# Query and key norm statistics merged per head, with the key scale row broadcast through a DRAM scratch for most heads

A Trainium2 kernel in Tile, reviewed for correctness before it was run.

## The reference

~~~python
import math
import jax, jax.numpy as jnp
from jax import lax
import numpy as np
D_MODEL = 2048
BATCH = 1
SEQ = 512
DEPTH = 1
MIX_WIDTH = D_MODEL
ATTN_WIDTH = MIX_WIDTH // 2
SSM_WIDTH = MIX_WIDTH - ATTN_WIDTH
ATTN_HEAD_DIM = 128
ATTN_HEADS = ATTN_WIDTH // ATTN_HEAD_DIM
MOBA_BLOCK = 256
MOBA_TOPK = 3
Q_CHUNK = 32
SSM_HEAD_DIM = 64
SSM_HEADS = SSM_WIDTH // SSM_HEAD_DIM
SSM_GROUPS = 2
SSM_HEADS_PER_GROUP = SSM_HEADS // SSM_GROUPS
SSM_STATE = 128
SSM_CONV = 4
SSD_CHUNK = 128
XBC_WIDTH = SSM_WIDTH + 2 * SSM_GROUPS * SSM_STATE
IN_COLS = 3 * ATTN_WIDTH + SSM_WIDTH + XBC_WIDTH + SSM_HEADS
SPLIT_POINTS = (ATTN_WIDTH, 2 * ATTN_WIDTH, 3 * ATTN_WIDTH,
                3 * ATTN_WIDTH + SSM_WIDTH, 3 * ATTN_WIDTH + SSM_WIDTH + XBC_WIDTH)
D_FF = 5632
FFN_CONV = 3
EPS = 1e-6
kernel_name = "hymba_moba_ssd_convglu"
def rms_norm(x, w):
    xf = x.astype(jnp.float32)
    y = xf * lax.rsqrt(jnp.mean(xf * xf, axis=-1, keepdims=True) + EPS)
    return (y * w.astype(jnp.float32)).astype(x.dtype)
def causal_dwconv(u, w, bias):
    k_width = w.shape[0]
    s = u.shape[1]
    up = jnp.pad(u, ((0, 0), (k_width - 1, 0), (0, 0)))
    out = bias + up[:, 0:s] * w[0]
    for j in range(1, k_width):
        out = out + up[:, j:j + s] * w[j]
    return out
def moba_attention(q, k, v):
    b, h, s, dh = q.shape
    nb = -(-s // MOBA_BLOCK)
    pad = nb * MOBA_BLOCK - s
    kb = jnp.pad(k, ((0, 0), (0, 0), (0, pad), (0, 0))).reshape(b, h, nb, MOBA_BLOCK, dh)
    vb = jnp.pad(v, ((0, 0), (0, 0), (0, pad), (0, 0))).reshape(b, h, nb, MOBA_BLOCK, dh)
    k_mean = jnp.mean(kb, axis=3)
    n_sel = min(MOBA_TOPK, nb - 1)
    scale = dh ** -0.5
    blk_ids = jnp.arange(nb, dtype=jnp.int32)
    key_off = jnp.arange(MOBA_BLOCK, dtype=jnp.int32)
    gather_blocks = jax.vmap(jax.vmap(lambda blocks, idx: blocks[idx]))
    nq = s // Q_CHUNK
    q_chunks = q.reshape(b, h, nq, Q_CHUNK, dh).transpose(2, 0, 1, 3, 4)
    def chunk_attend(args):
        qc, c = args
        q_pos = c * Q_CHUNK + jnp.arange(Q_CHUNK, dtype=jnp.int32)
        own = (c * Q_CHUNK) // MOBA_BLOCK
        k_own = lax.dynamic_index_in_dim(kb, own, axis=2, keepdims=False)
        v_own = lax.dynamic_index_in_dim(vb, own, axis=2, keepdims=False)
        k_pos = own * MOBA_BLOCK + key_off
        s_own = jnp.einsum('bhqd,bhkd->bhqk', qc, k_own).astype(jnp.float32) * scale
        s_own = jnp.where(k_pos[None, :] <= q_pos[:, None], s_own, -jnp.inf)
        if n_sel == 0:
            p_own = jax.nn.softmax(s_own, axis=-1).astype(v.dtype)
            return jnp.einsum('bhqk,bhkd->bhqd', p_own, v_own)
        gate = jnp.einsum('bhqd,bhnd->bhqn', qc, k_mean).astype(jnp.float32)
        gate = jnp.where(blk_ids < own, gate, -jnp.inf)
        _, sel = lax.top_k(gate, n_sel)
        valid = sel < own
        k_sel = gather_blocks(kb, sel)
        v_sel = gather_blocks(vb, sel)
        s_sel = jnp.einsum('bhqd,bhqjkd->bhqjk', qc, k_sel).astype(jnp.float32) * scale
        s_sel = jnp.where(valid[..., None], s_sel, -jnp.inf).reshape(b, h, Q_CHUNK, n_sel * MOBA_BLOCK)
        p = jax.nn.softmax(jnp.concatenate([s_sel, s_own], axis=-1), axis=-1).astype(v.dtype)
        p_sel = p[..., :n_sel * MOBA_BLOCK].reshape(b, h, Q_CHUNK, n_sel, MOBA_BLOCK)
        p_own = p[..., n_sel * MOBA_BLOCK:]
        return (jnp.einsum('bhqjk,bhqjkd->bhqd', p_sel, v_sel)
                + jnp.einsum('bhqk,bhkd->bhqd', p_own, v_own))
    out = lax.map(chunk_attend, (q_chunks, jnp.arange(nq, dtype=jnp.int32)))
    return out.transpose(1, 2, 0, 3, 4).reshape(b, h, s, dh)
def ssd_chunked_scan(xs, dt, a, bm, cm):
    b, s, g, r, p = xs.shape
    n = bm.shape[-1]
    nc = s // SSD_CHUNK
    L = SSD_CHUNK
    log_a = (dt * a).reshape(b, nc, L, g, r).transpose(0, 3, 4, 1, 2)
    xdt = (xs * dt[..., None]).reshape(b, nc, L, g, r, p)
    bc = bm.reshape(b, nc, L, g, n)
    cc = cm.reshape(b, nc, L, g, n)
    a_cum = jnp.cumsum(log_a, axis=-1)
    tril = jnp.tril(jnp.ones((L, L), dtype=bool))
    seg = a_cum[..., :, None] - a_cum[..., None, :]
    decay = jnp.where(tril, jnp.exp(jnp.where(tril, seg, 0.0)), 0.0)
    cb = jnp.einsum('bclgn,bcsgn->bgcls', cc, bc)
    y_diag = jnp.einsum('bgrcls,bcsgrp->bclgrp', cb[:, :, None] * decay, xdt)
    decay_to_end = jnp.exp(a_cum[..., -1:] - a_cum)
    chunk_states = jnp.einsum('bclgn,bgrcl,bclgrp->cbgrpn', bc, decay_to_end, xdt)
    chunk_decay = jnp.exp(a_cum[..., -1]).transpose(3, 0, 1, 2)
    def carry_state(h, inputs):
        st, dec = inputs
        return h * dec[..., None, None] + st, h
    h0 = jnp.zeros((b, g, r, p, n), xs.dtype)
    _, h_in = lax.scan(carry_state, h0, (chunk_states, chunk_decay))
    y_off = jnp.einsum('bclgn,cbgrpn,bgrcl->bclgrp', cc, h_in, jnp.exp(a_cum))
    return (y_diag + y_off).reshape(b, s, g, r, p)
def hybrid_layer(x, norm1_w, w_in, q_norm_w, k_norm_w, ssm_conv_w, ssm_conv_b, dt_bias, a_log,
                 d_skip, ssm_norm_w, w_out, norm2_w, w_up, ffn_conv_w, ffn_conv_b, w_down):
    b, s, _ = x.shape
    h = rms_norm(x, norm1_w)
    proj = h @ w_in
    q, k, v, z, xbc, dt_raw = jnp.split(proj, SPLIT_POINTS, axis=-1)
    q = rms_norm(q.reshape(b, s, ATTN_HEADS, ATTN_HEAD_DIM), q_norm_w).transpose(0, 2, 1, 3)
    k = rms_norm(k.reshape(b, s, ATTN_HEADS, ATTN_HEAD_DIM), k_norm_w).transpose(0, 2, 1, 3)
    v = v.reshape(b, s, ATTN_HEADS, ATTN_HEAD_DIM).transpose(0, 2, 1, 3)
    attn = moba_attention(q, k, v).transpose(0, 2, 1, 3).reshape(b, s, ATTN_WIDTH)
    xbc = jax.nn.silu(causal_dwconv(xbc, ssm_conv_w, ssm_conv_b))
    xs, bm, cm = jnp.split(xbc, (SSM_WIDTH, SSM_WIDTH + SSM_GROUPS * SSM_STATE), axis=-1)
    xs = xs.astype(jnp.float32).reshape(b, s, SSM_GROUPS, SSM_HEADS_PER_GROUP, SSM_HEAD_DIM)
    bm = bm.astype(jnp.float32).reshape(b, s, SSM_GROUPS, SSM_STATE)
    cm = cm.astype(jnp.float32).reshape(b, s, SSM_GROUPS, SSM_STATE)
    dt = jax.nn.softplus(dt_raw.astype(jnp.float32) + dt_bias.astype(jnp.float32))
    dt = dt.reshape(b, s, SSM_GROUPS, SSM_HEADS_PER_GROUP)
    a = -jnp.exp(a_log.astype(jnp.float32)).reshape(SSM_GROUPS, SSM_HEADS_PER_GROUP)
    y = ssd_chunked_scan(xs, dt, a, bm, cm)
    y = y + d_skip.astype(jnp.float32).reshape(SSM_GROUPS, SSM_HEADS_PER_GROUP)[:, :, None] * xs
    gate = jax.nn.silu(z.astype(jnp.float32)).reshape(b, s, SSM_GROUPS, SSM_HEADS_PER_GROUP * SSM_HEAD_DIM)
    y = y.reshape(b, s, SSM_GROUPS, SSM_HEADS_PER_GROUP * SSM_HEAD_DIM) * gate
    y = rms_norm(y, ssm_norm_w.reshape(SSM_GROUPS, SSM_HEADS_PER_GROUP * SSM_HEAD_DIM))
    ssm = y.reshape(b, s, SSM_WIDTH).astype(x.dtype)
    x = x + jnp.concatenate([attn, ssm], axis=-1) @ w_out
    h = rms_norm(x, norm2_w)
    u = causal_dwconv(h @ w_up, ffn_conv_w, ffn_conv_b)
    u_gate, u_val = jnp.split(u, 2, axis=-1)
    return x + (jax.nn.silu(u_gate) * u_val) @ w_down
def setup_inputs(seed: int = 0) -> dict:
    key = jax.random.key(seed)
    ks = jax.random.split(key, 17)
    def nrm(k, shape, scale):
        return jax.random.normal(k, shape, jnp.float32) * scale
    x = nrm(ks[0], (BATCH, SEQ, D_MODEL), 1.0)
    norm1_w = 1.0 + nrm(ks[1], (DEPTH, D_MODEL), 0.02)
    w_in = nrm(ks[2], (DEPTH, D_MODEL, IN_COLS), D_MODEL ** -0.5)
    q_norm_w = 1.0 + nrm(ks[3], (DEPTH, ATTN_HEAD_DIM), 0.02)
    k_norm_w = 1.0 + nrm(ks[4], (DEPTH, ATTN_HEAD_DIM), 0.02)
    ssm_conv_w = nrm(ks[5], (DEPTH, SSM_CONV, XBC_WIDTH), SSM_CONV ** -0.5)
    ssm_conv_b = nrm(ks[6], (DEPTH, XBC_WIDTH), 0.02)
    dt0 = jnp.exp(jax.random.uniform(ks[7], (DEPTH, SSM_HEADS), jnp.float32,
                                     minval=math.log(1e-3), maxval=math.log(1e-1)))
    dt_bias = dt0 + jnp.log(-jnp.expm1(-dt0))
    a_log = jnp.log(jax.random.uniform(ks[8], (DEPTH, SSM_HEADS), jnp.float32, minval=1.0, maxval=16.0))
    d_skip = 1.0 + nrm(ks[9], (DEPTH, SSM_HEADS), 0.1)
    ssm_norm_w = 1.0 + nrm(ks[10], (DEPTH, SSM_WIDTH), 0.02)
    w_out = nrm(ks[11], (DEPTH, MIX_WIDTH, D_MODEL), MIX_WIDTH ** -0.5)
    norm2_w = 1.0 + nrm(ks[12], (DEPTH, D_MODEL), 0.02)
    w_up = nrm(ks[13], (DEPTH, D_MODEL, 2 * D_FF), D_MODEL ** -0.5)
    ffn_conv_w = nrm(ks[14], (DEPTH, FFN_CONV, 2 * D_FF), FFN_CONV ** -0.5)
    ffn_conv_b = nrm(ks[15], (DEPTH, 2 * D_FF), 0.02)
    w_down = nrm(ks[16], (DEPTH, D_FF, D_MODEL), D_FF ** -0.5)
    return {"x": x, "norm1_w": norm1_w, "w_in": w_in, "q_norm_w": q_norm_w, "k_norm_w": k_norm_w,
            "ssm_conv_w": ssm_conv_w, "ssm_conv_b": ssm_conv_b, "dt_bias": dt_bias, "a_log": a_log,
            "d_skip": d_skip, "ssm_norm_w": ssm_norm_w, "w_out": w_out, "norm2_w": norm2_w,
            "w_up": w_up, "ffn_conv_w": ffn_conv_w, "ffn_conv_b": ffn_conv_b, "w_down": w_down}
def reference(x, norm1_w, w_in, q_norm_w, k_norm_w, ssm_conv_w, ssm_conv_b, dt_bias, a_log,
              d_skip, ssm_norm_w, w_out, norm2_w, w_up, ffn_conv_w, ffn_conv_b, w_down):
    for i in range(DEPTH):
        x = hybrid_layer(x, norm1_w[i], w_in[i], q_norm_w[i], k_norm_w[i], ssm_conv_w[i],
                         ssm_conv_b[i], dt_bias[i], a_log[i], d_skip[i], ssm_norm_w[i], w_out[i],
                         norm2_w[i], w_up[i], ffn_conv_w[i], ffn_conv_b[i], w_down[i])
    return x
_drawn_inputs = setup_inputs
def setup_inputs(seed=0):
    import zlib
    import numpy as np
    out = dict(_drawn_inputs(seed))
    spreads = {}
    factors = {'norm1_w': 2.95,
     'q_norm_w': 8.0,
     'k_norm_w': 8.0,
     'ssm_conv_b': 3.015,
     'ssm_norm_w': 4.67,
     'norm2_w': 4.558,
     'ffn_conv_b': 4.542,
     'd_skip': 24.324}
    for name, (base, spread) in spreads.items():
        noise = np.random.default_rng([zlib.crc32(name.encode()), seed]).standard_normal(out[name].shape)
        drawn = base * np.exp(spread * noise) if base else spread * noise
        out[name] = __import__('jax').numpy.asarray(drawn.astype(out[name].dtype))
    for name, factor in factors.items():
        out[name] = (out[name] * factor).astype(out[name].dtype)
    return out
~~~

## The kernel before

This version passed the check below.

Parts that the change does not touch are left out, as marked.

~~~python
import math
from contextlib import ExitStack
import concourse.bass as bass
import concourse.tile as tile
from concourse import mybir
from concourse._compat import with_exitstack
import concourse._compat as _compat
def _warn_once_fixed(msg, *args, **kwargs):
    kwargs.pop("level", None)
    pass
_compat.warn_once_per_call_stack = _warn_once_fixed
_compat.log.warn_once_per_call_stack = _warn_once_fixed
try:
    import concourse.bass as _b
    _b.log.warn_once_per_call_stack = _warn_once_fixed
except Exception:
    pass
F32 = mybir.dt.float32
F32R = mybir.dt.float32r
BF = mybir.dt.bfloat16
AF = mybir.ActivationFunctionType
OP = mybir.AluOpType
AX = mybir.AxisListType
D = 2048
S = 512
NK = D // 128
DH = 128
NH = 8
FF = 5632
NF = FF // 128
EPS = 1e-6
NEG = -1e30
# ... lines 33 to 37 left out
NPC = _n
_PC["fcw"], _PC["fcb"], NPF = 0, 264, 352
OT = [x for j in range(8) for x in (j, j + 8)]
PASSES = [(0, 7), (7, 8), (15, 7)]
KT1, KT3, K11, KT2, K21, K22, KT4 = range(7)
PLACE = [4, 5, 0, 6, 2, 3, 7]
KIND = {"P5": KT1, "P7": KT3, "P1": K11, "P6": KT2, "P2": K21, "P3": K22, "P4": KT4}
def plan():
    L = []
    def fm(c0):
        L.extend(("fm", c0, h) for h in range(2))
    XB = 4096
# ... lines 50 to 52 left out
    def pair(p):
        h = 2 * p
        fm(h * DH), fm(1024 + h * DH), fm(h * DH + DH)
        L.extend(("v", p, k) for k in range(0, NK, 4))
        fm(1024 + h * DH + DH)
    pair(0), pair(1)
    for i in range(4):
# ... lines 60 to 64 left out
OK_ORDER = list(range(8, 16)) + list(range(8))
def layout(x, norm1_w, w_in, q_norm_w, k_norm_w, ssm_conv_w, ssm_conv_b, dt_bias, a_log,
# ... lines 67 to 70 left out
    W = w_in[0].reshape(NK, 128, -1)
# ... lines 72 to 103 left out
    put("sw", ssm_norm_w[0].reshape(8, 128).T)
    put("qw", q_norm_w[0][:, None])
    put("kw", k_norm_w[0][:, None])
    for n, a in (("dtb", dt_bias), ("alog", a_log), ("dskip", d_skip)):
        put(n, np.broadcast_to(a[0][None], (128, 16)))
    put("scw", ssm_conv_w[0].reshape(4, 12, 128).transpose(2, 1, 0).reshape(128, 48))
    put("scb", ssm_conv_b[0].reshape(12, 128).T)
    put("fcw", ffn_conv_w[0].reshape(3, 88, 128).transpose(2, 1, 0).reshape(128, 264), pf)
    put("fcb", ffn_conv_b[0].reshape(88, 128).T, pf)
    return {"xT": xT, "wi": wi, "wz": wz, "wo": wo, "wu": wu, **{"wd%d" % p: c(w) for p, w in enumerate(wds)}, "pp": pp, "pf": pf}
class Paced:
    def __init__(self, eng, key, clk):
        self.eng, self.key, self.clk = eng, key, clk
    def cost(self, name, out, args):
        n = 1
        for d in out.shape[1:]:
            n *= d
        if self.key == "pe":
            if name == "transpose":
                return 0.11
# ... lines 124 to 133 left out
    def __getattr__(self, name):
        fn = getattr(self.eng, name)
        def call(out, *args, **kw):
            c = self.clk
            t = c[self.key]
            if c["last"][0] != self.key and self.key != "pe":
                t = max(t, c["last"][1])
            c[self.key] = t + self.cost(name, out, args)
# ... lines 142 to 145 left out
def body(ctx, tc, xT, wi, wz, wo, wu, wd0, wd1, wd2, pp, pf, outT, dbg={}):
    nc = tc.nc
    clk = {"pe": 0.0, "act": 0.0, "dve": 0.0, "pool": 0.0, "last": ("pe", 0.0)}
    V, A_, T, G = (Paced(e, k, clk) for e, k in
                   ((nc.vector, "dve"), (nc.scalar, "act"), (nc.tensor, "pe"), (nc.gpsimd, "pool")))
    spaces = iter(range(100))
    consts = ctx.enter_context(tc.tile_pool(name="consts", bufs=1))
    pstack = ExitStack()
    psum = pstack.enter_context(tc.tile_pool(name="psum", bufs=4, space=bass.MemoryType.PSUM))
    dram = ctx.enter_context(tc.tile_pool(name="scratch", bufs=1, space=bass.MemoryType.DRAM))
    ab, cw, work, pre = ExitStack(), ExitStack(), ExitStack(), ExitStack()
    wpool = ab.enter_context(tc.tile_pool(name="w", bufs=3))
    def space(pool, n):
        pool.tile([128, n // 4], F32, name="space%d" % next(spaces), bufs=1)
    abp = ab.enter_context(tc.tile_pool(name="ab", bufs=1))
    cpool = cw.enter_context(tc.tile_pool(name="c", bufs=1, side="right"))
    wk = work.enter_context(tc.tile_pool(name="work", bufs=1, side="right"))
    ctx.enter_context(tc.manual_schedule())
    def acc_tile():
        return psum.tile([128, 512], F32, name="acc", bufs=5)
    def sm_tile():
        return psum.tile([128, 512], F32, name="sm", bufs=3)
    RW = 1024
    WT, BEHIND_256 = 640, 112
    BEHIND = 2.5
# ... lines 171 to 181 left out
    def issue_dma(upto):
        while state["dma"] <= min(upto, len(raw_q) - 1):
            ci = state["dma"]
            src, width = raw_q[ci]
            r = wpool.tile([128, RW], F32, name="raw")
            if ci == 0:
                nc.sync.dma_start(r[:, :512], src[:, :512])
                nc.sync.dma_start(r[:, 512:width], src[:, 512:])
            else:
                nc.sync.dma_start(r[:, :width], src)
            raws[ci] = r
            state["dma"] += 1
    def issue_split(upto):
        while state["split"] <= min(upto, len(pieces) - 1):
            i = state["split"]
            ci, o, w, _ = pieces[i]
            issue_dma(ci)
            c = getattr(pieces[i][3], "at", 0)
            h = wpool.tile([128, WT], F32R, name="hi")[:, c:c + w]
            l = wpool.tile([128, WT], F32R, name="lo")[:, c:c + w]
            src = raws[ci][:, o:o + w]
            clk["last"] = ("pe", clk["pe"])
            A_.activation(h, src, AF.Copy)
            V.tensor_tensor(l, src, h.bitcast(F32), op=OP.subtract)
            his[i] = (h, l)
            ready[i] = clk["dve"]
            state["split"] += 1
    def dump(n, ap):
        if n in dbg:
            nc.sync.dma_start(dbg[n], ap)
    A = [abp.tile([128, S], F32R, name=f"A{k}") for k in range(NK)]
    B = [abp.tile([128, S], F32R, name=f"B{k}") for k in range(NK)]
    C = [cpool.tile([128, S], F32, name=f"C{k}") for k in range(NK)]
    par = consts.tile([128, NPC], F32, name="par")
    identf = consts.tile([128, 128], F32, name="identf")
    identb = consts.tile([128, 128], BF, name="identb")
    tri = consts.tile([128, 128], F32, name="tri")
    ones = consts.tile([128, 128], F32, name="ones")
    maskb = consts.tile([128, 256], BF, name="maskb")
    rbc = consts.tile([128, S], F32, name="rbc")
    rstd = consts.tile([128, 4], F32, name="rstd")
    epsms = consts.tile([128, 4], F32, name="epsms")
    nhalf = consts.tile([128, 8], F32, name="nhalf")
    ebase = consts.tile([128, 1], F32, name="ebase")
    ea_log = consts.tile([128, 16], F32, name="ea_log")
    def pc(name, i=0, n=1):
        o = _PC[name] + i
        return (p2["par"] if name[0] == "f" else par)[:, o:o + n]
    def make_consts():
        G.memset(ones, 1.0)
        G.memset(nhalf, -0.5)
        G.memset(ebase, math.e)
        G.memset(tri, 1.0)
        G.memset(identf, 1.0)
        G.affine_select(tri, tri, pattern=[[1, 128]], base=0, channel_multiplier=-1,
                        compare_op=OP.is_ge, fill=0.0)
        G.affine_select(identf, identf, pattern=[[1, 128]], base=0, channel_multiplier=-1,
                        compare_op=OP.is_equal, fill=0.0)
        V.tensor_copy(identb, identf)
        V.tensor_tensor(maskb[:, :128], tri, identf, op=OP.subtract)
        V.tensor_scalar(maskb[:, :128], maskb[:, :128], NEG, None, op0=OP.mult)
        V.memset(maskb[:, 128:], NEG)
    def stat_mm(ssq, p=None):
        p = sm_tile() if p is None else p
        for t in range(4):
            T.matmul(p[:, t:t + 1], ssq[:, t * 128:(t + 1) * 128], ones[:, 0:1], start=True, stop=True)
        V.tensor_scalar(rstd, p[:, 0:4], 1.0 / D, EPS, op0=OP.mult, op1=OP.add)
    def stat_bc(p=None):
        p = sm_tile() if p is None else p
        for t in range(4):
            T.transpose(p[:, t * 128:(t + 1) * 128], rstd[:, t:t + 1].to_broadcast([128, 128]), identf)
        A_.activation(rbc, p, AF.Copy)
    def g_norm1(ssq):
        yield
        stat_mm(ssq)
        V.tensor_scalar(epsms, rstd, EPS, None, op0=OP.mult)
        G.tensor_tensor(rstd, rstd, nhalf[:, 0:4], op=OP.pow)
        G.tensor_tensor(ea_log, ebase.to_broadcast([128, 16]), pc("alog", 0, 16), op=OP.pow)
        yield
        stat_bc()
        st["n1"] = True
    def tmp():
        return wk.tile([128, 516], F32, name="t", bufs=5)
    u_t = wk.tile([128, 516], F32, name="u")
    st = {}
    gens = []
    def spawn(g, urgent=False):
        step([g, 0.0, urgent, 0])
    def step(e):
        clk["last"] = ("pe", clk["pe"])
        old = clk["pe"], clk["act"], clk["dve"], clk["pool"]
        e[3] = 0
        try:
            say = next(e[0])
        except StopIteration:
            if e in gens:
                gens.remove(e)
            return
        if old != (clk["pe"], clk["act"], clk["dve"], clk["pool"]):
            e[1] = max(clk[k] for k in ("pe", "act", "dve", "pool") if k != "pool" or clk[k] != old[3]) + 0.3
        if e not in gens:
            e[2] = e[2] or say == "soon"
            gens.append(e)
        elif say == "soon":
            e[2] = True
        elif say == "later":
            e[2] = False
    def advance(force=False):
        for e in list(gens):
            e[3] += 1
            ready_ = clk["pe"] >= e[1]
            if force or (e[2] and (ready_ or e[3] > 1)) or \
                    (ready_ and max(clk["act"], clk["dve"]) < clk["pe"] + BEHIND):
                step(e)
    locks = set()
    def lock(n):
        while n in locks:
            yield
        locks.add(n)
    def ssm_group(g):
        return dict(xs=wk.tile([128, 4, 512], F32, name="xs"),
                    Bf=wk.tile([128, S], F32, name="Bf"), Bt=wk.tile([128, 4, 128], F32, name="Bt"),
                    Cf=wk.tile([128, S], F32, name="Cf"), sz=wk.tile([128, 4, 512], F32, name="sz"))
    def g_conv(acc, ci, sg, kind, fi):
        V.tensor_tensor(u_t[:, 3:515], acc, rbc, op=OP.mult)
        t = tmp()
        A_.activation(t[:, :S], u_t[:, 3:515], AF.Identity, bias=pc("scb", ci), scale=pc("scw", ci * 4 + 3))
        for j in range(3):
# ... lines 310 to 312 left out
        if kind == "xs":
            s = tmp()[:, :S]
        else:
            s = sg[kind]
# ... lines 317 to 319 left out
        if kind == "Cf":
            return
        p = sm_tile()
        for c in range(4):
            T.transpose(p[:, c * 128:(c + 1) * 128], s[:, c * 128:(c + 1) * 128], identf)
        dst = sg["xs"][:, :, fi * 128:(fi + 1) * 128] if kind == "xs" else sg["Bt"]
        A_.activation(dst, p.rearrange("p (c f) -> p c f", c=4), AF.Copy)
    dtr = wk.tile([128, 4, 16], F32, name="dtr")
    loga = wk.tile([128, 4, 16], F32, name="loga")
    def g_dt():
# ... lines 330 to 332 left out
        xde = wk.tile([128, 512], F32, name="xde")
        na, e, s, s2, q = (xde[:, i * 64:(i + 1) * 64] for i in range(5))
        V.scalar_tensor_tensor(na, d, -1.0, d, op0=OP.mult, op1=OP.min)
        G.tensor_tensor(e, ebase.to_broadcast([128, 64]), na, op=OP.pow)
        for _ in range(4):
            yield
        V.tensor_scalar(s, e, 2.0, None, op0=OP.add)
        V.reciprocal(s, s)
        V.tensor_tensor(s, e, s, op=OP.mult)
        V.tensor_tensor(s2, s, s, op=OP.mult)
        V.tensor_scalar(q, s2, 1.0 / 17, None, op0=OP.mult)
        for n in (15, 13, 11, 9, 7, 5, 3):
            V.scalar_tensor_tensor(q, q, 1.0 / n, s2, op0=OP.add, op1=OP.mult)
        V.scalar_tensor_tensor(q, q, 1.0, s, op0=OP.add, op1=OP.mult)
        V.tensor_scalar(d, d, 0.0, None, op0=OP.max)
        V.scalar_tensor_tensor(d, q, 2.0, d, op0=OP.mult, op1=OP.add)
        V.scalar_tensor_tensor(loga, dtr, -1.0, ea_log[:, None, :].to_broadcast([128, 4, 16]),
                               op0=OP.mult, op1=OP.mult)
        st["dt"] = True
    def g_ssm(g, sg):
        while "dt" not in st or "sz%d" % g not in st:
            yield
        hs = slice(g * 8, g * 8 + 8)
        acs = wk.tile([128, 4, 8], F32, name="acs")
        ex = wk.tile([128, 3, 4, 8], F32, name="ex")
        la = wk.tile([128, 4, 8], F32, name="la")
        V.tensor_copy(la, loga[:, :, hs])
        yield
        p = sm_tile()
        for i, m in enumerate((tri, ones)):
            T.matmul(p[:, i * 32:(i + 1) * 32], m, la.rearrange("p a b -> p (a b)"), start=True, stop=True)
        fl = lambda i: ex[:, i].rearrange("p a b -> p (a b)")
# ... lines 365 to 369 left out
        h = wk.tile([128, 512], F32, name="h")
        yield
        pr = sm_tile()
        T.transpose(pr[:32, :128], acs.rearrange("p a b -> p (a b)"), identf)
        row = wk.tile([32, 128], F32, name="row")
        V.tensor_copy(row, pr[:32, :128])
        drow = dram.tile([4, 8, 128], F32, name="drow%d" % g)
        nc.sync.dma_start(drow.rearrange("a b c -> (a b) c"), row)
        pb = sm_tile()
        for c in range(4):
            cs = slice(c * 128, (c + 1) * 128)
            T.matmul(pb[:, cs], sg["Bf"][:, cs], sg["Cf"][:, cs], start=True, stop=True)
        cbm = sg["Bf"].rearrange("p (a b) -> p a b", a=4)
        V.tensor_tensor(cbm, pb.rearrange("p (a b) -> p a b", a=4), tri[:, None, :].to_broadcast([128, 4, 128]),
                        op=OP.mult)
        bc = lambda x: x[:, :, None].to_broadcast([128, 8, 64])
        hv = lambda x: x.rearrange("p (a b) -> p a b", a=8)
        for c in range(4):
            cs = slice(c * 128, (c + 1) * 128)
            E = [wk.tile([128, 4, 128], F32, name="E", bufs=2) for _ in range(2)]
            for i in range(2):
                nc.sync.dma_start(E[i], drow[c:c + 1, 4 * i:4 * i + 4, :].to_broadcast([128, 4, 128]))
            yield
            yield
# ... lines 394 to 399 left out
            xdt = wk.tile([128, 512], F32, name="xdt")
            xde = wk.tile([128, 512], F32, name="xde")
            V.tensor_tensor(hv(xdt), hv(sg["xs"][:, c, :]), bc(dtr[:, c, hs]), op=OP.mult)
            for i in range(2):
                V.tensor_tensor(E[i], E[i], cbm[:, c:c + 1, :].to_broadcast([128, 4, 128]), op=OP.mult)
            if c < 3:
                V.tensor_tensor(hv(xde), hv(xdt), bc(ex[:, 1, c, :]), op=OP.mult)
            yield
            yield
            pd = sm_tile()
            for hh in range(8):
                T.matmul(pd[:, hh * 64:(hh + 1) * 64], E[hh // 4][:, hh % 4, :],
                         xdt[:, hh * 64:(hh + 1) * 64], start=True, stop=True)
            y = wk.tile([128, 512], F32, name="y")
            V.tensor_tensor(hv(y), hv(sg["xs"][:, c, :]), bc(pc("dskip", g * 8, 8)), op=OP.mult)
            V.tensor_tensor(y, y, pd, op=OP.add)
            if c > 0:
                po = sm_tile()
                T.matmul(po, sg["Cf"][:, cs], h, start=True, stop=True)
                t = tmp()[:, :S]
                V.tensor_tensor(hv(t), hv(po), bc(ex[:, 0, c, :]), op=OP.mult)
                V.tensor_tensor(y, y, t, op=OP.add)
            if c < 3:
                ps = sm_tile()
                T.matmul(ps, sg["Bt"][:, c, :], xde, start=True, stop=True)
                if c == 0:
                    A_.activation(h, ps, AF.Copy)
                else:
                    V.tensor_tensor(hv(h), hv(h), bc(ex[:, 2, c, :]), op=OP.mult)
                    V.tensor_tensor(h, h, ps, op=OP.add)
            yield
            V.tensor_tensor(y, y, sg["sz"][:, c, :], op=OP.mult)
            t = tmp()[:, :S]
            ss = wk.tile([128, 1], F32, name="ss", bufs=2)
            A_.activation(t, y, AF.Square, accum_out=ss)
            V.tensor_scalar(ss, ss, 1.0 / 512, EPS, op0=OP.mult, op1=OP.add)
            G.tensor_tensor(ss, ss, nhalf[:, 0:1], op=OP.pow)
            V.tensor_scalar(y, y, ss, None, op0=OP.mult)
            yield
            yield
            pt = sm_tile()
            for f in range(4):
                T.transpose(pt[:, f * 128:(f + 1) * 128], y[:, f * 128:(f + 1) * 128], identf)
            for f in range(4):
                i = g * 4 + f
                A_.activation(C[8 + i][:, cs], pt[:, f * 128:(f + 1) * 128], AF.Copy, scale=pc("sw", i))
        st["ssm%d" % g] = True
    def g_q(acc, hd):
        qh = wk.tile([128, S], F32R, name="qh", bufs=2)
        ql = wk.tile([128, S], F32R, name="ql", bufs=2)
        A_.activation(qh, acc, AF.Copy, scale=pc("qw"))
        V.scalar_tensor_tensor(ql, acc, pc("qw"), qh.bitcast(F32), op0=OP.mult, op1=OP.subtract)
        sq = tmp()[:, :S]
        A_.activation(sq, acc, AF.Square)
        hd["q"] = (qh, ql)
        yield "soon"
        scq = wk.tile([128, 4], F32, name="scq", bufs=3)
        p = sm_tile()
        for t in range(4):
            T.matmul(p[:, t:t + 1], sq[:, t * 128:(t + 1) * 128], ones[:, 0:1], start=True, stop=True)
        V.scalar_tensor_tensor(scq, p[:, 0:4], 1.0 / DH, epsms, op0=OP.mult, op1=OP.add)
        G.tensor_tensor(scq, scq, nhalf[:, 0:4], op=OP.pow)
        V.tensor_scalar(scq, scq, DH ** -0.5, None, op0=OP.mult)
        hd["scq"] = scq
    def g_head(acc, hd):
        kt = wk.tile([128, S], F32, name="kt")
        A_.activation(kt, acc, AF.Copy, scale=pc("kw"))
        sq = tmp()[:, :S]
        A_.activation(sq, acc, AF.Square)
        yield "soon"
        rk = wk.tile([128, 4], F32, name="rk", bufs=2)
        p = sm_tile()
        for t in range(4):
            T.matmul(p[:, t:t + 1], sq[:, t * 128:(t + 1) * 128], ones[:, 0:1], start=True, stop=True)
        V.scalar_tensor_tensor(rk, p[:, 0:4], 1.0 / DH, epsms, op0=OP.mult, op1=OP.add)
        G.tensor_tensor(rk, rk, nhalf[:, 0:4], op=OP.pow)
        yield "later"
        yield from lock("kh")
        p = sm_tile()
        for t in range(4):
            T.transpose(p[:, t * 128:(t + 1) * 128], rk[:, t:t + 1].to_broadcast([128, 128]), identf)
        kh = wk.tile([128, S], F32R, name="kh")
        kl = wk.tile([128, S], F32R, name="kl")
        V.tensor_tensor(kt, kt, p, op=OP.mult)
        A_.activation(kh, kt, AF.Copy)
        V.tensor_tensor(kl, kt, kh.bitcast(F32), op=OP.subtract)
        qh, ql = hd["q"]
        for half in range(2):
            yield
            w = 256 * (half + 1)
            nb_ = half + 1
            Pt = [wk.tile([128, 512], F32, name="P", bufs=2) for _ in range(nb_)]
            def pv(i):
                return Pt[i][:, :w] if half else Pt[0][:, i * 256:(i + 1) * 256]
            ps = [sm_tile() for _ in range(nb_)]
            def sv(i):
                return ps[i][:, :w] if half else ps[0][:, i * 256:(i + 1) * 256]
            mx = wk.tile([128, 2], F32, name="mx", bufs=2)
            sm = wk.tile([128, 2], F32, name="sum", bufs=2)
            nb = wk.tile([128, 2], F32, name="nb", bufs=2)
            for i in range(2):
                qs = slice((2 * half + i) * 128, (2 * half + i + 1) * 128)
                T.matmul(sv(i), qh[:, qs], kh[:, :w], start=True, stop=False)
                T.matmul(sv(i), qh[:, qs], kl[:, :w], start=False, stop=False)
                T.matmul(sv(i), ql[:, qs], kh[:, :w], start=False, stop=False)
                o = w - 256 + 128 * i
                T.matmul(sv(i)[:, o:], identb, maskb[:, :w - o], start=False, stop=True)
                if half:
                    V.reduce_max(mx[:, i:i + 1], sv(i), axis=AX.X)
            if not half:
                V.reduce_max(mx, ps[0].rearrange("p (a b) -> p a b", a=2), axis=AX.X)
            V.scalar_tensor_tensor(nb, mx, -1.0, hd["scq"][:, 2 * half:2 * half + 2], op0=OP.mult, op1=OP.mult)
            for i in range(2):
                t = 2 * half + i
                A_.activation(pv(i), sv(i), AF.Exp, bias=nb[:, i:i + 1], scale=hd["scq"][:, t:t + 1],
                              accum_out=sm[:, i:i + 1])
            V.reciprocal(sm, sm)
            for i in range(2):
                V.tensor_scalar(pv(i), pv(i), sm[:, i:i + 1], None, op0=OP.mult)
            if half:
                locks.discard("kh")
            yield
            yield from lock("PT")
            ph = wk.tile([128, 4, 256], F32R, name="PTh")
            pl = wk.tile([128, 4, 256], F32R, name="PTl")
            for b2 in range(nb_):
                p = sm_tile()
                for b in range(2):
                    for i in range(2):
                        T.transpose(p[:, b * 256 + i * 128:b * 256 + (i + 1) * 128],
                                    pv(i)[:, (2 * b2 + b) * 128:(2 * b2 + b + 1) * 128], identf)
                hv = ph[:, 2 * b2:2 * b2 + 2, :].rearrange("p a b -> p (a b)")
                A_.activation(hv, p, AF.Copy)
                V.tensor_tensor(pl[:, 2 * b2:2 * b2 + 2, :].rearrange("p a b -> p (a b)"), p,
                                hv.bitcast(F32), op=OP.subtract)
            yield
            while "v" not in hd["pair"]:
                yield
            vh, vl = hd["pair"]["v"]
            po = sm_tile()
            hc = slice((hd["i"] % 2) * 128, (hd["i"] % 2) * 128 + 128)
            nkb = 2 * nb_
            for b in range(nkb):
# ... lines 543 to 545 left out
            locks.discard("PT")
            A_.activation(C[hd["i"]][:, half * 256:(half + 1) * 256], po[:, :256], AF.Copy)
        st["head%d" % hd["i"]] = True
    def mm3(out, ah, al, bh, bl, first, last):
        T.matmul(out, ah, bh, start=first, stop=False)
        T.matmul(out, ah, bl, start=False, stop=False)
        T.matmul(out, al, bh, start=False, stop=last)
    def fm_uses(R, k0, nks, nk_tot, box, done):
# ... lines 554 to 567 left out
        return uses
    def wide_use(R, k, box, done, pre=None):
        def use(h, l):
            if pre is not None:
                pre(k)
            if k == 0:
# ... lines 574 to 600 left out
    XR = lambda k: (A[k], B[k])
    ssq_box = {}
    def load_x(k):
        t = tmp()[:, :S]
        nc.sync.dma_start(t, xT[k])
        ssq_box[k] = t
# ... lines 607 to 610 left out
    def sq_x(k):
        t = ssq_box.pop(k)
        if k == 0:
            ssq_box["s"] = wk.tile([128, S], F32, name="y")
            A_.activation(ssq_box["s"], t, AF.Square)
        else:
            A_.activation(t, t, AF.Square)
            V.tensor_tensor(ssq_box["s"], ssq_box["s"], t, op=OP.add)
    sgs = {}
# ... lines 620 to 629 left out
    def conv_done(g, kind, ci, fi=0):
# ... lines 631 to 634 left out
        return done
    def wide(done, srcs, R, pre=None, tok=False):
        box = {}
        for k in range(0, NK, 2):
# ... lines 639 to 650 left out
    def g_first():
        while "n1" not in st:
            yield
        for t in range(4):
# ... lines 655 to 665 left out
    def z0_done(half):
        def done(t, acc):
            sz = sgs[0]["sz"]
            if half == 0:
                V.scalar_tensor_tensor(dtr[:, t, :], acc[:, 248:264], rstd[:, t:t + 1], pc("dtb", 0, 16),
                                       op0=OP.mult, op1=OP.add)
                A_.activation(sz[:, t, 0:248], acc[:, 0:248], AF.Silu, scale=rstd[:, t:t + 1])
                if t == 3:
                    spawn(g_dt())
            else:
                A_.activation(sz[:, t, 248:512], acc[:, 0:264], AF.Silu, scale=rstd[:, t:t + 1])
                if t == 3:
                    st["sz0"] = True
# ... lines 679 to 684 left out
    def add_pair(p):
# ... lines 686 to 691 left out
        def v_done(t, acc):
            if t == 0:
                vb["v"] = (wk.tile([128, 4, 256], F32R, name="vh"), wk.tile([128, 4, 256], F32R, name="vl"))
            vh, vl = vb["v"]
            A_.activation(vh[:, t, :], acc[:, :256], AF.Copy, scale=rstd[:, t:t + 1])
            V.scalar_tensor_tensor(vl[:, t, :], acc[:, :256], rstd[:, t:t + 1], vh[:, t, :].bitcast(F32),
                                   op0=OP.mult, op1=OP.subtract)
            if t == 3:
# ... lines 700 to 710 left out
    def z1_done(t, acc):
        A_.activation(sgs[1]["sz"][:, t, :], acc, AF.Silu, scale=rstd[:, t:t + 1])
        if t == 3:
            st["sz1"] = True
# ... lines 715 to 718 left out
    def split_mix(i):
        k = OK_ORDER[i]
        name = "ssm%d" % ((k - 8) // 4) if k >= 8 else "head%d" % k
        while name not in st:
            advance(True)
        dump("mix%d" % k, C[k])
# ... lines 725 to 727 left out
    def phase2():
        while gens:
            advance(True)
        work.close()
        cw.close()
        p2["cmb"] = ctx.enter_context(tc.tile_pool(name="cmb", bufs=1, side="right"))
        p2["kinds"] = [None] * 7
        for t in (KT1, KT3, K11, KT2, K21):
            p2["kinds"][t] = cmb_tile(t)
        p2["pool"] = work.enter_context(tc.tile_pool(name="work2", bufs=1, side="right"))
        p2["pre"] = pre.enter_context(tc.tile_pool(name="pre", bufs=1, side="right"))
        p2["ssq"] = rbc
    def cmb_tile(t):
        pool = p2["cmb"] if t < K22 else p2["cmbl"]
        return pool.tile([128, 2, 8, 256], F32R, name="cmb%d" % t)
    x2d = [dram.tile([128, 2, S], F32, name="x2d%d" % j) for j in range(NK // 2)]
    xd = dram.tile([128, 8, 2, 256], F32, name="xd")
    xin = {}
    def load_xin(i):
        xin[i] = p2["pool"].tile([128, S], F32, name="xin", bufs=4)
        nc.sync.dma_start(xin[i], xT[OT[i]])
    def sums(E, g, part=None):
        if part != 1:
            E.tensor_tensor(g[:, 4:6, :], g[:, 1:4:2, :], g[:, 0:2, :], op=OP.subtract)
# ... lines 752 to 754 left out
    def square(t, i):
        if i == 0:
            A_.activation(p2["ssq"], t, AF.Square)
        else:
            q = p2["pool"].tile([128, S], F32, name="sq")
            A_.activation(q, t, AF.Square)
            V.tensor_tensor(p2["ssq"], p2["ssq"], q, op=OP.add)
    def g_x2(acc, i):
# ... lines 763 to 769 left out
        if i % 2 == 0:
            p2["g%d" % (i // 2)] = p2["pool"].tile([128, 8, 256], F32, name="gx", bufs=2)
# ... lines 772 to 799 left out
        if i == NK - 1:
            q = box["ps"].tile([128, 512], F32, name="y")
            A_.activation(q, t, AF.Square)
            yield
            V.tensor_tensor(p2["ssq"], p2["ssq"], q, op=OP.add)
# ... lines 805 to 809 left out
    MR = lambda k: (A[k], B[k])
# ... lines 811 to 818 left out
    def early_split(x, src):
        h, l = (p2["pre"].tile([128, 1024], F32R, name=n + x) for n in ("hi", "lo"))
# ... lines 821 to 823 left out
    def early_sum():
        pre_op["s"] = p2["pre"].tile([128, 1024], F32, name="sum0")
# ... lines 826 to 834 left out
    make_consts()
    A_.activation(nhalf[:, 7:8], nhalf[:, 7:8], AF.Copy)
    warm = psum.tile([128, 512], F32, name="acc", bufs=5)
    for _ in range(10):
        T.matmul(warm[:, :128], ones, ones, start=True, stop=True)
    V.memset(u_t[:, 0:3], 0.0)
    prep_x(0)
# ... lines 842 to 850 left out
    for j in range(NK):
        mix_at.setdefault(j - (3 if j < 14 else 2), []).append(j)
    for i, (ci, o, w, use) in enumerate(pieces):
        issue_dma(ci + 3)
        clk["pe"] = max(clk["pe"], ready.get(i, 0.0))
        use(*his.pop(i))
        issue_split(i + 3)
# ... lines 858 to 866 left out
        advance()
    while gens:
        advance(True)
    ab.close()
    ve, se, pe, po, sy = nc.vector, nc.scalar, nc.tensor, nc.gpsimd, nc.sync
    lp = ctx.enter_context(tc.tile_pool(name="w2", bufs=1, reuse_waits="tile"))
    p2["cmbl"] = lp
    def side_tile(pool, shape, name, bufs=1):
        return pool.tile([128] + shape, F32, name=name, bufs=bufs)
    groups = []
    up_kinds = p2["kinds"]
    for i in range(NF):
        groups.append(dict(ph="up", i=i, n=8, kinds=up_kinds,
                           src={"11": wu[4 * i], "12": wu[4 * i + 1], "21": wu[4 * i + 2], "22": wu[4 * i + 3]}))
    for p, (f, n) in enumerate(PASSES):
        kinds = [None] * 7
        for m in range(NK // 2):
            w = (wd0, wd1, wd2)[p][m]
# ... lines 885 to 892 left out
    ENTRY = "P5x P3o P1x P4o P6x P5y P2x P1y P7x P6y P2y P3x P7y P4x P3y"
    CYCLE = "P5x P4o P1x P5y P6x P1y P2x P6y P7x P2y P3x P7y P4x P3y"
    EXIT = "P5x P4o P1x P5y P6x P1y P7x P6y P3x P2x P4x P7y P2y"
    LAST = "P5x P3o P1x P4o P6x P5y P2x P1y P7x P6y P3x P7y P4x P3y P2y P4y"
    ORDER = {NF - 2: ENTRY, NF: CYCLE, NF + 2: EXIT, NF + 6: ENTRY, NF + 8: CYCLE, NF + 10: EXIT,
# ... lines 898 to 901 left out
    gi = 1
    while gi < len(groups):
        order = ORDER.get(gi, "P5x P3o P1x P4o P6x P2x P7x")
        for w in order.split():
# ... lines 906 to 909 left out
    def load(gi, name):
        if name == "21":
            r = lp.tile([128, 1024], F32, name="rawb", bufs=2)
        else:
            r = lp.tile([128, 1024], F32, name="rawa", bufs=4)
        sy.dma_start(r[:, :cols(gi)], groups[gi]["src"][name[:2]])
        raw[gi, name] = r
    def add(gi, name):
# ... lines 918 to 922 left out
        if name == "s1":
            chain[gi] = box["ps"].tile([128, 1024], F32, name="s", bufs=2)
# ... lines 925 to 935 left out
    SOURCE = {"P1": "11", "P2": "12", "P4": "22b", "P7": "21"}
    def split(k):
# ... lines 938 to 942 left out
        h = lp.tile([128, 1024], F32R, name="hi2", bufs=3)
        se.activation(h[:, :n], src[:, :n], AF.Copy)
        parts[k] = (h, src)
    def split_lo(k):
# ... lines 947 to 950 left out
        l = lp.tile([128, 1024], F32R, name="lo2", bufs=2)
# ... lines 952 to 975 left out
    gd = [dram.tile([128, n, 8, 256], F32, name="gd%d" % p) for p, (f, n) in enumerate(PASSES)]
# ... lines 977 to 1001 left out
    def down_pool():
        up_stack.close()
        box["pool"] = ctx.enter_context(tc.tile_pool(name="down", bufs=1, side="right", reuse_waits="tile"))
# ... lines 1005 to 1018 left out
    def twin(kinds, n):
        box["twin"] = lp.tile([128, 8, 256], F32R, name="twin")
# ... lines 1021 to 1026 left out
    def x_split(n):
# ... lines 1028 to 1036 left out
        if n == 3:
            space(lp, 64)
            twin(up_kinds, 8)
    for n, slot in enumerate((3, 4, 5, 6)):
        at(slot, x_split, n)
    box = {}
    DEPOSIT = lambda g: g["p"] < 2 or g["m"] < 3
# ... lines 1044 to 1115 left out
    def down_acc(gi):
# ... lines 1117 to 1124 left out
        if not DEPOSIT(g):
            sy.dma_start(a, x2d[m])
    for gi, g in enumerate(groups):
        if g["ph"] == "down":
            p5 = pos[gi, "P5"]
            at(p5 - (1 if DEPOSIT(g) else 6), down_acc, gi, where=after)
    up_stack = ExitStack()
    def start_up():
        pre.close()
        work.close()
        box["pool"] = up_stack.enter_context(tc.tile_pool(name="up", bufs=1, side="right", reuse_waits="tile"))
        box["depth"] = 3
        for n in ("ug0", "uv0", "ug1", "uv1"):
            box[n] = box["pool"].tile([128, 516], F32, name=n)
            ve.memset(box[n][:, 0:2], 0.0)
        x_load(1), x_load(2)
    at(4, lambda: stat_mm(p2["ssq"], box["ps"].tile([128, 512], F32, name="y")))
    at(5, lambda: G.tensor_tensor(rstd, rstd, nhalf[:, 0:4], op=OP.pow))
    at(6, lambda: stat_bc(box["ps"].tile([128, 512], F32, name="y")))
    def run(slot, where=events):
# ... lines 1145 to 1153 left out
    for n in range(2):
        po.memset(lp.tile([128, 1024], F32, name="rawa", bufs=4)[:, :1], 0.0)
    for name in ("12", "11", "21"):
        load(0, name)
    p2["s2"] = lp.tile([128, 1024], F32, name="acc_s", bufs=2)
    p2["par"] = lp.tile([128, NPF], F32, name="par2")
# ... lines 1160 to 1169 left out
    box["ps"] = ctx.enter_context(tc.tile_pool(name="psum2", bufs=2, space=bass.MemoryType.PSUM,
                                               reuse_waits="tile"))
    ve.memset(box["ps"].tile([128, 512], F32, name="x")[:, :1], 0.0)
# ... lines 1173 to 1180 left out
    for k, (gi, x) in enumerate(items):
        g = groups[gi]
        if x == "P5" and gi or k == 0:
            g["X"] = box["ps"].tile([128, 512], F32, name="x")
        if x == "P2":
            g["Y"] = box["ps"].tile([128, 512], F32, name="y")
# ... lines 1187 to 1191 left out
        if x == "P3" and (gi in (1, 2, 4, 15, 30) or gi >= NF and g["m"] in (1, 2, 4)):
            tw = box["twin"]
            for a, b, last in ((h, bk[:, 1], False), (h, tw, False), (l, tw, True)):
                for q in range(n):
                    pe.matmul(out, a[:, q * 128:(q + 1) * 128], b[:, q, :], start=False,
                              stop=last and q == n - 1, skip_group_check=True)
            (up_after if g["ph"] == "up" else down_after)(g, x)
            step_slot(k)
            continue
        for part in ((range(n - 1), range(n - 1, n)) if k < 4 else (range(n),)):
            for q in part:
                w = h[:, q * 128:(q + 1) * 128]
                pe.matmul(out, w, bk[:, 0, q, :], start=fresh and q == 0, stop=False, skip_group_check=True)
                pe.matmul(out, w, bk[:, 1, q, :], start=False, stop=False, skip_group_check=True)
            for q in part:
                pe.matmul(out, l[:, q * 128:(q + 1) * 128], bk[:, 0, q, :], start=False, stop=q == n - 1,
                          skip_group_check=True)
        if k == 0:
# ... lines 1210 to 1218 left out
_DRAM = ["xT", "wi", "wz", "wo", "wu", "wd0", "wd1", "wd2", "pp", "pf"]
def kernel(**inputs):
    import numpy as _np
    import concourse.bacc as _bacc
    import concourse.tile as _tile
    from concourse.bass_utils import run_bass_kernel_spmd as _run
    nc = _bacc.Bacc("TRN2", target_bir_lowering=False, num_devices=1, dynamic_dma_scratch_size=1024)
    arrays = layout(**{k: _np.asarray(v) for k, v in inputs.items()})
    args = [nc.dram_tensor(n, arrays[n].shape, mybir.dt.from_np(arrays[n].dtype), kind="ExternalInput").ap()
            for n in _DRAM]
    args.append(nc.dram_tensor("outT", (NK, 128, S), F32, kind="ExternalOutput").ap())
# ... lines 1230 to 1232 left out
    y = r.results[0]["outT"].reshape(D, S)
    return _np.ascontiguousarray(y.T)[None]
~~~

## The change

The query and key RMS statistics of a head are computed together in `g_head`: eight one-column matmuls into one PSUM tile, one add of `eps8`, and one power on GpSimd. The softmax factor is folded in, using a ones column with `EPS * DH` for q and a `1/DH` column with `EPS` for k. For heads 0 to 5 the key scale is spread over all partitions by two GpSimd-queue DMAs through a DRAM tile, which takes four PE transposes and a PSUM slot off the busy engines. The last two heads keep the transposes because the DMA latency could not be hidden at the tail.

~~~diff
--- before.py
+++ after.py
@@ -219,9 +219,10 @@
     ones = consts.tile([128, 128], F32, name="ones")
     maskb = consts.tile([128, 256], BF, name="maskb")
     rbc = consts.tile([128, S], F32, name="rbc")
     rstd = consts.tile([128, 4], F32, name="rstd")
-    epsms = consts.tile([128, 4], F32, name="epsms")
+    eps8 = consts.tile([128, 8], F32, name="eps8")
+    statc = consts.tile([128, 2], F32, name="statc")
     nhalf = consts.tile([128, 8], F32, name="nhalf")
     ebase = consts.tile([128, 1], F32, name="ebase")
     ea_log = consts.tile([128, 16], F32, name="ea_log")
     def pc(name, i=0, n=1):
@@ -230,8 +231,10 @@
     def make_consts():
         G.memset(ones, 1.0)
         G.memset(nhalf, -0.5)
         G.memset(ebase, math.e)
+        G.memset(statc[:, 0:1], 1.0)
+        G.memset(statc[:, 1:2], 1.0 / DH)
         G.memset(tri, 1.0)
         G.memset(identf, 1.0)
         G.affine_select(tri, tri, pattern=[[1, 128]], base=0, channel_multiplier=-1,
                         compare_op=OP.is_ge, fill=0.0)
@@ -253,9 +256,10 @@
         A_.activation(rbc, p, AF.Copy)
     def g_norm1(ssq):
         yield
         stat_mm(ssq)
-        V.tensor_scalar(epsms, rstd, EPS, None, op0=OP.mult)
+        V.tensor_scalar(eps8[:, 0:4], rstd, EPS * DH, None, op0=OP.mult)
+        V.tensor_scalar(eps8[:, 4:8], rstd, EPS, None, op0=OP.mult)
         G.tensor_tensor(rstd, rstd, nhalf[:, 0:4], op=OP.pow)
         G.tensor_tensor(ea_log, ebase.to_broadcast([128, 16]), pc("alog", 0, 16), op=OP.pow)
         yield
         stat_bc()
@@ -444,41 +448,47 @@
                 i = g * 4 + f
                 A_.activation(C[8 + i][:, cs], pt[:, f * 128:(f + 1) * 128], AF.Copy, scale=pc("sw", i))
         st["ssm%d" % g] = True
     def g_q(acc, hd):
-        qh = wk.tile([128, S], F32R, name="qh", bufs=2)
-        ql = wk.tile([128, S], F32R, name="ql", bufs=2)
+        qh = wk.tile([128, S], F32R, name="qh", bufs=3)
+        ql = wk.tile([128, S], F32R, name="ql", bufs=3)
         A_.activation(qh, acc, AF.Copy, scale=pc("qw"))
         V.scalar_tensor_tensor(ql, acc, pc("qw"), qh.bitcast(F32), op0=OP.mult, op1=OP.subtract)
-        sq = tmp()[:, :S]
-        A_.activation(sq, acc, AF.Square)
+        hd["sq"] = wk.tile([128, S], F32, name="sqq")
+        A_.activation(hd["sq"], acc, AF.Square)
         hd["q"] = (qh, ql)
-        yield "soon"
-        scq = wk.tile([128, 4], F32, name="scq", bufs=3)
-        p = sm_tile()
-        for t in range(4):
-            T.matmul(p[:, t:t + 1], sq[:, t * 128:(t + 1) * 128], ones[:, 0:1], start=True, stop=True)
-        V.scalar_tensor_tensor(scq, p[:, 0:4], 1.0 / DH, epsms, op0=OP.mult, op1=OP.add)
-        G.tensor_tensor(scq, scq, nhalf[:, 0:4], op=OP.pow)
-        V.tensor_scalar(scq, scq, DH ** -0.5, None, op0=OP.mult)
-        hd["scq"] = scq
+        yield
     def g_head(acc, hd):
         kt = wk.tile([128, S], F32, name="kt")
         A_.activation(kt, acc, AF.Copy, scale=pc("kw"))
         sq = tmp()[:, :S]
         A_.activation(sq, acc, AF.Square)
         yield "soon"
-        rk = wk.tile([128, 4], F32, name="rk", bufs=2)
+        rs = wk.tile([128, 8], F32, name="rs", bufs=3)
         p = sm_tile()
-        for t in range(4):
-            T.matmul(p[:, t:t + 1], sq[:, t * 128:(t + 1) * 128], ones[:, 0:1], start=True, stop=True)
-        V.scalar_tensor_tensor(rk, p[:, 0:4], 1.0 / DH, epsms, op0=OP.mult, op1=OP.add)
-        G.tensor_tensor(rk, rk, nhalf[:, 0:4], op=OP.pow)
-        yield "later"
-        yield from lock("kh")
-        p = sm_tile()
-        for t in range(4):
-            T.transpose(p[:, t * 128:(t + 1) * 128], rk[:, t:t + 1].to_broadcast([128, 128]), identf)
+        for i, x in enumerate((hd["sq"], sq)):
+            for t in range(4):
+                T.matmul(p[:, 4 * i + t:4 * i + t + 1], x[:, t * 128:(t + 1) * 128], statc[:, i:i + 1],
+                         start=True, stop=True)
+        V.tensor_tensor(rs, p[:, 0:8], eps8, op=OP.add)
+        G.tensor_tensor(rs, rs, nhalf, op=OP.pow)
+        hd["scq"], rk = rs[:, 0:4], rs[:, 4:8]
+        if hd["i"] < 6:
+            rkd = dram.tile([4, 128], F32, name="rkd%d" % hd["i"])
+            p = wk.tile([128, S], F32, name="rkb")
+            nc.gpsimd.dma_start(rkd.rearrange("a b -> b a"), rk)
+            nc.gpsimd.dma_start(p, rkd.rearrange("a b -> (a b)")[None, :].to_broadcast([128, S]))
+            due = clk["pe"] + 9.0
+            yield "later"
+            while clk["pe"] < due:
+                yield
+            yield from lock("kh")
+        else:
+            yield "later"
+            yield from lock("kh")
+            p = sm_tile()
+            for t in range(4):
+                T.transpose(p[:, t * 128:(t + 1) * 128], rk[:, t:t + 1].to_broadcast([128, 128]), identf)
         kh = wk.tile([128, S], F32R, name="kh")
         kl = wk.tile([128, S], F32R, name="kl")
         V.tensor_tensor(kt, kt, p, op=OP.mult)
         A_.activation(kh, kt, AF.Copy)
~~~

## The check

The check is the build for the chip, then a run in the instruction-level simulator with its race detector on. The run must end, and the outputs must be finite and agree with the reference within bounds. The ways it can end:

A. it passes
B. a data race: two accesses to the same memory (SBUF, PSUM or DRAM) that nothing orders, a PSUM bank conflict among them
C. a semaphore race: a wait that different increments can meet, or an increment or clear that is not ordered with a wait and can change what the wait sees
D. deadlock or hang: instructions wait on each other for ever, whether the build finds the cycle, the simulator stops, or the run times out
E. NaN or inf turns up in an output or on the way
F. wrong values: finite, but they differ from the reference by more than the check allows
G. a read of memory that was never written or still holds another tile's data, or an access out of bounds
H. the build refuses the kernel: no space, an operand or instruction that the hardware rules do not allow, or a check of the builder such as low-precision accumulation
I. the chip stops the program with an error

## The review, before the run

**Numerics.** When `eps8` is filled, `rstd` still holds mean square plus EPS, because the in-place `pow` comes after both `tensor_scalar` lines.
- The old q scale was `(sum/DH + EPS*ms)^-0.5 * DH^-0.5`. That equals `(sum + EPS*DH*ms)^-0.5`, which is column 0 of `statc` with `eps8[:, 0:4]`.
- The k scale uses 1/128, exact in fp32, with `eps8[:, 4:8]`.
- `nhalf` has all eight columns at -0.5. The early ACT copy of column 7 onto itself leaves the value unchanged.

**Layout of the round trip.** `rk[p,t]` goes to `rkd[t,p]` and is read flat as column `t*128+p` on every partition. The transposes of `rk[:, t:t+1].to_broadcast` give the same layout. All 512 words are written before they are read, and each head has its own DRAM name.

**Ordering of the round trip.** The chain is Pool `pow`, DMA out, DMA in, DVE multiply. All of it uses Tile tiles, and `drow` already relies on Tile ordering a DRAM write before its read. The 9 µs `due` only paces the trace and is not needed for correctness.

**PSUM.** Eight `start=True, stop=True` columns share a bank. Each is a single matmul, so clearing the flags loses no partial sum. All eight are read in the same step. The add takes one PSUM input, and `statc` is written in `make_consts`.

**`sqq`, one slot.** It is written in `g_q(h)` and read in the second step of `g_head(h)`. That step follows `yield "soon"`, which `advance` forces by its second call. The next writer, `g_q(h+1)`, is a whole `fm` column later. That is two 1024-wide chunks cut to at most 640, so at least four pieces. The reads are traced first.

**`kt` and `rkb`, one slot each.** This is the tightest place. `kt(h)` must be consumed before k of head h+1 finishes.
- The shortest gaps visible in `pair` are k1 to k2 and possibly k5 to k6: two columns, at least eight pieces. A column is 48 matmuls of 512, about 10 µs, so the gap is about 20 µs.
- The statistics step comes within two advances, and the 9 µs wait costs about four pieces. The multiply then lands around piece five to seven.
- `kh` should be free: head 0 drops it two steps after v arrives, and v precedes k1 by a column.
- A backlog beyond `BEHIND` could eat the remaining slack, and that would be a slot deadlock.
- `rkb(h+1)` is first written after `kt(h+1)`, so it has more room.

**`qh`/`ql` and `rs`.** Three slots each. Reuse comes three heads later, beyond the added 9 µs.

**Locks.** The due loop runs before `lock("kh")`, so it holds nothing. `PT` is taken after `kh`, as before.

**Pool queue.** The second DMA waits on the first and on an earlier DVE read. Both waits look backwards in the trace, so they form no cycle.

**SBUF.** C is 32 KiB, A and B 64 KiB, the weight pool 27 KiB, constants about 5 KiB and the visible work tiles about 82 KiB, so about 210 KiB before. The change adds four 2 KiB tiles and reaches about 218 KiB. The Trainium skill's SBUF page gives 224 KiB active, and the scratch here is 1 KiB. It fits by roughly 5 KiB if the omitted lines hold no large tile. The constants grow by a few dozen bytes, which also moves phase two.

**Descriptors.** The write to `rkd.rearrange("a b -> b a")` has a stride-128 last dim, so it makes 512 four-byte descriptors. The Trainium skill's DMA page has such a dim lower to one descriptor per element. That is about 33 per engine. With 16-byte descriptors and `dynamic_dma_scratch_size=1024`, about 64 per engine fit if each engine's ring has one partition. The read-back adds about nine. The pattern is inefficient but legal unless the builder refuses strided or Pool DMAs at this scratch size.

Least trusted: the strided GpSimd DMA with the small scratch, then the `kt` slack.

A 70%, B 3%, C 1%, D 9%, E 1%, F 3%, G 2%, H 10%, I 1%.

Forecast: A.

## The result

The version passed the check. It also gave the right result on a Trainium2 chip.

## An earlier try

An earlier version of this change deadlocked:

~~~text
DeadlockException: Deadlock detected!
Tile qh_4976 (needed by I-4978, InstActivation from kernel.py::143) is waiting for a slot of tag 'qh' (without tag= or offset=, a tile's tag is its name) of pool 'work' (bufs=2); all of that tag's slots are held by qh_4163, qh_4738.
Tile raw_5092 (needed by I-5093, InstDMACopy from kernel.py::191) is waiting for a slot of tag 'raw' (without tag= or offset=, a tile's tag is its name) of pool 'w' (bufs=3); all of that tag's slots are held by raw_4842, raw_4939, raw_4986.
Tile sm_5072 (needed by I-5081, InstMatmult from kernel.py::143) is waiting for a slot of tag 'sm' (without tag= or offset=, a tile's tag is its name) of pool 'psum' (bufs=3); all of that tag's slots are held by sm_5020, sm_5056, sm_5071.
If the tiles on a line above must be live at the same time, raise bufs= for their tag or give some of them another tag.
  line 1240, in kernel: with _tile.TileContext(nc) as tc:
~~~

From that version to this one:

~~~diff
--- before.py
+++ after.py
@@ -443,23 +443,23 @@
             yield
             pt = sm_tile()
             for f in range(4):
                 T.transpose(pt[:, f * 128:(f + 1) * 128], y[:, f * 128:(f + 1) * 128], identf)
             for f in range(4):
                 i = g * 4 + f
                 A_.activation(C[8 + i][:, cs], pt[:, f * 128:(f + 1) * 128], AF.Copy, scale=pc("sw", i))
         st["ssm%d" % g] = True
     def g_q(acc, hd):
-        qh = wk.tile([128, S], F32R, name="qh", bufs=2)
-        ql = wk.tile([128, S], F32R, name="ql", bufs=2)
+        qh = wk.tile([128, S], F32R, name="qh", bufs=3)
+        ql = wk.tile([128, S], F32R, name="ql", bufs=3)
         A_.activation(qh, acc, AF.Copy, scale=pc("qw"))
         V.scalar_tensor_tensor(ql, acc, pc("qw"), qh.bitcast(F32), op0=OP.mult, op1=OP.subtract)
-        hd["sq"] = wk.tile([128, S], F32, name="sqq", bufs=2)
+        hd["sq"] = wk.tile([128, S], F32, name="sqq")
         A_.activation(hd["sq"], acc, AF.Square)
         hd["q"] = (qh, ql)
         yield
     def g_head(acc, hd):
         kt = wk.tile([128, S], F32, name="kt")
         A_.activation(kt, acc, AF.Copy, scale=pc("kw"))
         sq = tmp()[:, :S]
         A_.activation(sq, acc, AF.Square)
         yield "soon"
@@ -468,19 +468,19 @@
         for i, x in enumerate((hd["sq"], sq)):
             for t in range(4):
                 T.matmul(p[:, 4 * i + t:4 * i + t + 1], x[:, t * 128:(t + 1) * 128], statc[:, i:i + 1],
                          start=True, stop=True)
         V.tensor_tensor(rs, p[:, 0:8], eps8, op=OP.add)
         G.tensor_tensor(rs, rs, nhalf, op=OP.pow)
         hd["scq"], rk = rs[:, 0:4], rs[:, 4:8]
         if hd["i"] < 6:
             rkd = dram.tile([4, 128], F32, name="rkd%d" % hd["i"])
-            p = wk.tile([128, S], F32, name="rkb", bufs=2)
+            p = wk.tile([128, S], F32, name="rkb")
             nc.gpsimd.dma_start(rkd.rearrange("a b -> b a"), rk)
             nc.gpsimd.dma_start(p, rkd.rearrange("a b -> (a b)")[None, :].to_broadcast([128, S]))
             due = clk["pe"] + 9.0
             yield "later"
             while clk["pe"] < due:
                 yield
             yield from lock("kh")
         else:
             yield "later"
~~~

## Which parts matter

Each of these was run through the same check:

- the change without its part at lines 234 to 234 (from `G.memset(tri, 1.0)`) of the kernel before: was refused by the build ("  line 1238, in kernel: with _tile.TileContext(nc) as tc:")

## Why

**Query slots decide.** `qh` and `ql` are written in `g_q`. They are last read by the score matmuls of the second half in `g_head`, such as `T.matmul(sv(i), ql[:, qs], kh[:, :w], start=False, stop=False)`. For heads 0 to 5 the change puts `while clk["pe"] < due: yield` with `due = clk["pe"] + 9.0` in front of those matmuls. The main loop meanwhile keeps tracing weight pieces and later `g_q` calls, so each query pair lives across more of the trace.

The earlier try had the same delay with `bufs=2` and deadlocked. In code order the holders qh_4163 and qh_4738 come first, then the waiter qh_4976, needed by the activation I-4978. That wait can last for ever only if the holders' remaining readers are traced after I-4978 or depend on something that is. Scores read `kh`, which ACT writes, and the later half also follows ACT's Exp and probability copies, so such readers end up behind the stalled ACT.

The other two waiters, sm_5072 and raw_5092, have later numbers. The holders sm_5020, sm_5056 and sm_5071 and the holder raw_4986 also come after I-4978. They read as consequences, since ACT copies weight chunks and evacuates many `sm` tiles. Those links are inferred; the message prints only slots and holders.

The passing version differs only in three places: `qh` and `ql` go from two slots to three, while `sqq` and `rkb` go from two to one. Fewer slots of `sqq` and `rkb` give no slot to a `qh` tile, so the third query slot is the repair as far as the message shows. It takes no more SBUF than that try: 8 KiB of two-slot tiles gave up 4 KiB and 4 KiB was added.

**Single slots.** `hd["sq"]` is last read by the statistics matmuls in the second step of `g_head`. `yield "soon"` makes that step urgent, and in `pair` the whole query column of the next head is traced after k of one head completes and before `g_q` of the next starts. `rkb` is read once, by `V.tensor_tensor(kt, kt, p, op=OP.mult)`. The pass shows that one slot is enough for both, and for `kt`, under this pacing. How much slack remains is not shown. A larger number than 9.0 would narrow it for `kt`: its next writer is an ACT copy, while `A_.activation(kh, kt, AF.Copy)` must still run on ACT (not run).

**DRAM round trip.** `rkd.rearrange("a b -> b a")` stores `rk[p, t]` at flat index `t*128+p`, the column order that the transposes gave. Each head has its own name, `"rkd%d" % hd["i"]`. The order pow, store, load, multiply rests on tile dependencies, as the older `drow` path does. The 9.0 only paces the trace and guards no data.

**Constants.** `statc` must be written before the statistics matmuls. Without the inserted memset lines the build refused the kernel. Only the location of that error is printed, so the exact complaint is not known; a tile read with no writer is what the code shows.

**Numerics.** Both `eps8` lines read `rstd` before `G.tensor_tensor(rstd, rstd, nhalf[:, 0:4], op=OP.pow)` overwrites it. `(sum + EPS*DH*ms)^-0.5` equals the former mean form times `DH ** -0.5`. Filling `eps8` after the power would have scaled the epsilon by the wrong quantity (not run).

**Not settled.** No run separates the three slot edits, and none tells whether heads 6 and 7 would also pass through DRAM.

## On a chip

The Trainium skill's DMA page says that two DMAs on one queue are not ordered by the queue, so the load of `rkd` is safe on a chip only if it waits for the store's full completion count; a pass in the simulator rests on its model of that. The version also gave the right result on a Trainium2 chip, which covers this point for that run; nothing shown tells whether the round trip saves time.

## The review in hindsight

The forecast was right. The steps that carried it were the slot-by-slot walk over `sqq`, `kt`, `rkb` and `qh`, the algebra of `eps8`, and the index check of the `rkd` layout.

There is one real flaw of emphasis. The review called `kt` and `rkb` "the tightest place" and gave the query tiles two short sentences: "Three slots each. Reuse comes three heads later, beyond the added 9 µs." That compares the reuse distance with the 9 µs alone. A query pair lives until the second-half scores, which also come after the `kh` lock, the first half's `PT` lock and the wait for `"v"`. Following that lifetime would have pointed to why `bufs` went from 2 to 3; `qh` is the tag of the earliest waiter in the earlier try with two slots.

The place named least trusted, the strided GpSimd DMA with the small scratch, was accepted by the build and ran.

## What to carry to other kernels

When a change delays a consumer in the trace, recount the slots of every tile that the consumer still holds, not only of the tiles that the change adds. Here the new `sqq` and `rkb` passed with one slot each, and the old `qh` tag had the earliest waiter in the deadlock. In a deadlock report, sort the waiters by number: the earliest one is the first suspect, and later waits on other tags may be consequences of it.
